# A change to a kernel

A Trainium2 kernel in raw Bass. Each change is traced through the code before it is run; then its result is given, and at the end why.

## The inputs

From the reference program:

~~~python
D_MODEL = 1024
BATCH = 1
SEQ = 512
DEPTH = 1
N_META = 16
BLOCK = 128
WINDOW = 128
PAD_FRONT = BLOCK - N_META
ATTN_HEADS = 8
ATTN_KV_HEADS = 2
HEAD_DIM = 64
ROPE_THETA = 10000.0
ATTN_Q_W = ATTN_HEADS * HEAD_DIM
ATTN_KV_W = ATTN_KV_HEADS * HEAD_DIM
GLA_HEADS = 4
GLA_KEY_DIM = 64
GLA_VAL_DIM = 128
GLA_K_W = GLA_HEADS * GLA_KEY_DIM
GLA_V_W = GLA_HEADS * GLA_VAL_DIM
GLA_GATE_RANK = 16
GLA_GATE_NORM = 16.0
GLA_CHUNK = 64
N_GROUPS = 4
EXPERTS_PER_GROUP = 8
EXPERT_TOP_K = 2
EXPERT_FF = 256
NORM_EPS = 1e-6
MASK_VALUE = -1e30
IN_WIDTHS = (ATTN_Q_W, ATTN_KV_W, ATTN_KV_W,
             GLA_K_W, GLA_K_W, GLA_V_W, GLA_V_W,
             GLA_GATE_RANK,
             D_MODEL, D_MODEL)
IN_TOTAL = sum(IN_WIDTHS)
kernel_name = "hybrid_swa_sink_gla_hmoe_meta"
_drawn_inputs = setup_inputs
def setup_inputs(seed: int = 0) -> dict:
    key = jax.random.key(seed)
    ks = jax.random.split(key, 20)
    f32 = jnp.float32
    def nrm(k, shape, scale):
        return jax.random.normal(k, shape, f32) * scale
    L = DEPTH
    E = EXPERTS_PER_GROUP
    return {
        "x": nrm(ks[0], (BATCH, SEQ, D_MODEL), 1.0),
        "meta_tokens": nrm(ks[1], (N_META, D_MODEL), 1.0),
        "norm1_w": 1.0 + nrm(ks[2], (L, D_MODEL), 0.02),
        "w_in": nrm(ks[3], (L, D_MODEL, IN_TOTAL), D_MODEL ** -0.5),
        "q_norm_w": 1.0 + nrm(ks[4], (L, HEAD_DIM), 0.02),
        "k_norm_w": 1.0 + nrm(ks[5], (L, HEAD_DIM), 0.02),
        "attn_sinks": nrm(ks[6], (L, ATTN_HEADS), 0.5),
        "gla_gate_up": nrm(ks[7], (L, GLA_GATE_RANK, GLA_K_W), GLA_GATE_RANK ** -0.5),
        "gla_gate_bias": nrm(ks[8], (L, GLA_K_W), 0.02),
        "gla_norm_w": 1.0 + nrm(ks[9], (L, GLA_VAL_DIM), 0.02),
        "w_attn_branch": nrm(ks[10], (L, ATTN_Q_W, D_MODEL), ATTN_Q_W ** -0.5),
        "w_gla_branch": nrm(ks[11], (L, GLA_V_W, D_MODEL), GLA_V_W ** -0.5),
        "w_out": nrm(ks[12], (L, D_MODEL, D_MODEL), D_MODEL ** -0.5),
        "norm2_w": 1.0 + nrm(ks[13], (L, D_MODEL), 0.02),
        "router_group": nrm(ks[14], (L, D_MODEL, N_GROUPS), D_MODEL ** -0.5),
        "router_expert": nrm(ks[15], (L, N_GROUPS, D_MODEL, E), D_MODEL ** -0.5),
        "expert_w_gate": nrm(ks[16], (L, N_GROUPS, E, D_MODEL, EXPERT_FF), D_MODEL ** -0.5),
        "expert_w_up": nrm(ks[17], (L, N_GROUPS, E, D_MODEL, EXPERT_FF), D_MODEL ** -0.5),
        "expert_w_down": nrm(ks[18], (L, N_GROUPS, E, EXPERT_FF, D_MODEL), EXPERT_FF ** -0.5),
    }
def setup_inputs(seed=0):
    import zlib
    import numpy as np
    out = dict(_drawn_inputs(seed))
    spreads = {}
    factors = {'q_norm_w': 8.0,
     'k_norm_w': 7.59,
     'attn_sinks': 8.0,
     'gla_gate_bias': 7.129,
     'gla_norm_w': 3.216,
     'norm2_w': 2.89}
    for name, (base, spread) in spreads.items():
        noise = np.random.default_rng([zlib.crc32(name.encode()), seed]).standard_normal(out[name].shape)
        drawn = base * np.exp(spread * noise) if base else spread * noise
        out[name] = __import__('jax').numpy.asarray(drawn.astype(out[name].dtype))
    for name, factor in factors.items():
        out[name] = (out[name] * factor).astype(out[name].dtype)
    return out
~~~

## The kernel

This version passes the check below. Parts that the changes do not touch are left out, as marked.

~~~python
from contextlib import ExitStack
import numpy as np
import concourse.bass as bass
from concourse import mybir
F32 = mybir.dt.float32
F32R = mybir.dt.float32r
BF16 = mybir.dt.bfloat16
U32 = mybir.dt.uint32
I32 = mybir.dt.int32
ALU = mybir.AluOpType
ACT = mybir.ActivationFunctionType
AX = mybir.AxisListType
D = 1024
T = 512
P = 128
NB = T // P
KT = D // P
NM = 16
XC = NM + T
HQ, HKV, DH = 8, 2, 64
GH, GK, GV = 4, 64, 128
GC = 64
NCH = T // GC
RANK = 16
NG, EPG, FF = 4, 8, 256
NE = NG * EPG
EPS = 1e-6
SCALE = DH ** -0.5
NEG = -1e30
CW = 256
SLOT = 64
PAIRS = NE // 2
BODIES = PAIRS // 2
RING = 5
ZERO_AT = 6
ROW_BODIES = (4, 5)
ROW_GROUP = 2
STAGES = 3
ADDED = BODIES - len(ROW_BODIES)
PART = 32
PARTS = (0, 2, 3, 5)
PACK = PART + NM
GU_BANK = (0, 1)
H_BANK = 5
FIRST_H_BANKS = (3, 7)
DOWN_BANKS = ((4, 5), (6, 7))
ROWS_BANKS = (0, 1, 3, 2)
W_BANK = 2
SCATTER_BANKS = (4, 7, 5, 6)
LATE_BANKS = (4, 7, 0, 6)
LAST_BANKS = (0, 1, 2, 3, 4, 5, 6, 7)
PICK_BANKS = (1, 2, 3, 5)
TOTAL_BANK = 0
QA, KA, QG, KG, VG, RG, GD, GA, GG = 0, 512, 768, 1024, 1280, 1792, 2304, 2320, 3344
LOGITS = 2 * NG + NE
WO = 22
KW = P + NM
CST = {}
_o = 0
for _n, _w in (("ident", 128), ("mask", 288), ("cc", NB * DH), ("ss", NB * DH), ("ccm", DH), ("ssm", DH),
               ("slots", SLOT), ("pad", LOGITS), ("att_mask", 128), ("tok", NB + 1), ("copies", 128), ("own_head", HQ)):
    CST[_n] = (_o, _o + _w)
    _o += _w
NCST = _o
def shape_tables():
    c = np.zeros((P, NCST + T), np.float32)
    c[:, NCST:] = np.arange(T, dtype=np.float32) - 2 * T
    def put(name, value):
        a, b = CST[name]
        c[:value.shape[0], a:b] = value.reshape(value.shape[0], -1)
    i, j = np.arange(P)[:, None], np.arange(P)[None, :]
    put("ident", np.eye(P, dtype=np.float32))
    prev = np.where(j > i, 0.0, NEG)
# ... lines 74 to 77 left out
    def angles(pos):
        a = pos.astype(np.float32)[..., None] * inv
        return (np.concatenate([np.cos(a), np.cos(a)], -1), np.concatenate([-np.sin(a), np.sin(a)], -1))
    cc, ss = angles(NM + np.arange(T).reshape(NB, P).T)
# ... lines 82 to 86 left out
    put("slots", np.tile(np.arange(1, SLOT + 1, dtype=np.float32), (P, 1)))
# ... lines 88 to 91 left out
    put("tok", np.concatenate([np.tile(np.arange(NB, dtype=np.float32) * P - 2 * T, (P, 1)), i.astype(np.float32)], 1))
    put("copies", (np.arange(NM)[:, None] == j % NM).astype(np.float32))
    heads = np.arange(HQ)[None, :]
    put("own_head", (i // NM == 2 * (heads % 4) + heads // 4).astype(np.float32))
    return c
class Banks:
    def __init__(self, tiles, full, free, families):
        self.tiles, self.full, self.free, self.families = tiles, full, free, families
        self.uses = [0] * len(tiles)
        self.turn = {f: 0 for f in families}
        self.where = {}
    def take(self, pe, family, name):
        ring = self.families[family]
        b = ring[self.turn[family] % len(ring)]
        self.turn[family] += 1
        if self.uses[b]:
            pe.wait_ge(self.free[b], self.uses[b])
        self.uses[b] += 1
        self.where[name] = (b, self.uses[b])
        return self.tiles[b]
    def done(self, name):
        return self.full[self.where[name][0]]
    def filled(self, name):
        b, n = self.where[name]
        return self.full[b], n
    def get(self, name):
        return self.tiles[self.where[name][0]]
    def read(self, name):
        return self.free[self.where[name][0]]
    def emptied(self, name):
        b, n = self.where[name]
        return self.free[b], n
def weight_chunks():
    out = [("gd", GD, RANK, KT), ("qg", QG, CW, KT), ("kg", KG, CW, KT), ("vg", VG, CW, KT), ("vg", VG + CW, CW, KT),
           ("kva", KA, CW, KT), ("qa", QA, CW, KT), ("qa", QA + CW, CW, KT), ("rg", RG, CW, KT), ("rg", RG + CW, CW, KT)]
    for q in range(4):
        out += [("ga", GA + q * CW, CW, KT), ("gg", GG + q * CW, CW, KT)]
    for half in range(2):
        out += [("wg", half * 512, 512, 4), ("wa", half * 512, 512, 4)]
    out += [("wo", q * CW, CW, KT) for q in range(4)]
    return out
CHUNKS = weight_chunks()
NCHUNK = len(CHUNKS)
EARLY_DMAS = 2
CONST_DMAS = 18
def split_buffer(c):
    return c % 2 if c < WO else (2, 3, 0, 1)[c - WO]
def last_unit(c):
    kind = CHUNKS[c][0]
    if kind in ("gd", "kg", "vg", "kva"):
        return ("unit", c, "m")
    return ("unit", c, 1 if kind in ("qg", "ga", "gg") else 3)
# ... lines 144 to 165 left out
    def product(n):
        b, i = pairs[n]
        return [("PV", b, i)] + ([("onorm", b)] if i == 3 else [])
# ... lines 169 to 205 left out
SCHEDULE = schedule()
HI_ORDER = [step[1] for step in SCHEDULE if step[0] in ("prep", "hi")]
LO_ORDER = [step[1] for step in SCHEDULE if step[0] in ("prep", "lo")]
RG_ORDER = [step[1:] for step in SCHEDULE if step[0] == "unit" and CHUNKS[step[1]][0] == "rg"]
def layer_kernel(nc, x, meta_tokens, norm1_w, w_in, q_norm_w, k_norm_w, attn_sinks, gla_gate_up, gla_gate_bias,
                 gla_norm_w, w_attn_branch, w_gla_branch, w_out, norm2_w, router_rows, norm2_rows,
                 expert_w_gate, expert_w_up, expert_w_down, table, triangle, rows_hbm, out):
    with ExitStack() as ctx:
        def sb(name, shape, dt=F32):
            return ctx.enter_context(nc.sbuf_tensor(name, shape, dt))
        def sem(name):
            return ctx.enter_context(nc.semaphore(name))
        h = sb("h", [P, NB, D])
        cst = sb("cst", [P, NCST])
# ... lines 220 to 233 left out
        def C(name, rows=P):
            a, b = CST[name]
            return cst[0:rows, a:b]
# ... lines 237 to 241 left out
        def at(name, offset, shape, dt=F32):
            size = int(np.prod(shape[1:])) * 4
            assert offset + size <= arena_size, (name, offset, size, arena_size)
            return nc.alloc_sbuf_tensor_at(name, shape, dt, offset=arena_start + offset)
# ... lines 246 to 251 left out
        G = 82 * K1
# ... lines 253 to 278 left out
        Q = G + 64 * K1 + 256
# ... lines 280 to 282 left out
        Y = Q + 8 * K1
# ... lines 284 to 296 left out
        def more(name, shape, dt=F32):
            t = at(name, place[0], shape, dt)
            place[0] += (int(np.prod(shape[1:])) * (2 if dt == BF16 else 4) + 31) // 32 * 32
            return t
# ... lines 301 to 327 left out
        WE = arena_size - 96 * K1
# ... lines 329 to 331 left out
        group = more("group", [P, NB, 4, NG])
# ... lines 333 to 338 left out
        n_round = more("n_round", [P, 12])
        rounds_i = more("rounds_i", [P, 1], I32)
# ... lines 341 to 344 left out
        y_no = more("y_no", [P, PAIRS], U32)
        back_no = more("back_no", [P, 2, NB], U32)
        flags = logits[:, :, 0:NE]
        spare = C("mask")
        y_name = spare[:, 0:PAIRS]
        row_name = spare[:, PAIRS:2 * PAIRS]
        back_name = spare[:, 2 * PAIRS:2 * PAIRS + 3 * NB].rearrange("p (c b) -> p c b", b=NB)
        member = spare[:, 2 * PAIRS + 3 * NB:2 * PAIRS + 4 * NB]
        last_round = spare[:, 2 * PAIRS + 4 * NB:2 * PAIRS + 4 * NB + 1]
# ... lines 354 to 368 left out
        y_hbm = nc.dram_tensor("y_hbm", (2 * T, D), F32, kind="Internal").ap()
# ... lines 370 to 376 left out
        def view(t, rows, groups):
            return t[0:rows, 0:groups * DH].rearrange("p (g d) -> p g d", d=DH)
        tiles = [ctx.enter_context(nc.psum_tensor(f"bank{i}", [P, 512], F32)) for i in range(8)]
# ... lines 380 to 425 left out
        s_pe = sem("tensor_chain")
        s_dve = sem("vector_chain")
        s_act = sem("scalar_chain")
        s_pool = sem("gpsimd_chain")
# ... lines 430 to 439 left out
        s_choice = sem("experts_chosen")
        s_rounds = sem("rounds_known")
        s_rank = sem("ranks_moved")
        s_rowhi = sem("rows_hi")
# ... lines 444 to 447 left out
        def sem2(name):
            return [sem(f"{name}{i}") for i in range(2)]
# ... lines 450 to 475 left out
        def w_source(c):
            kind, c0, n, kt = CHUNKS[c]
            if kind == "wa":
                return w_attn_branch[0, :, c0:c0 + n].rearrange("(k p) n -> p k n", p=P)
            if kind == "wg":
                return w_gla_branch[0, :, c0:c0 + n].rearrange("(k p) n -> p k n", p=P)
            if kind == "wo":
                return w_out[0, :, c0:c0 + n].rearrange("(k p) n -> p k n", p=P)
            return w_in[0, :, c0:c0 + n].rearrange("(p k) n -> p k n", k=KT)
        def w_view(t, c):
            kind, c0, n, kt = CHUNKS[c]
            return t[:, 0:kt * n].rearrange("p (k n) -> p k n", k=kt)
        def split(t, c, own):
            return own if c == 0 else w_view(t[split_buffer(c)], c)
        def raw_view(c):
            if c in (WO, WO + 1):
                return w_view(wo_raw[c - WO], c)
            return w_view(wraw[c % 2], c)
        def hi_count(c):
            return HI_ORDER.index(c) + 1
        def lo_count(c):
            return LO_ORDER.index(c) + 1
        def by_block(t):
            return t.rearrange("p (b t) -> p b t", b=NB)
        def by_chunk(b):
            return h[:, b, :].rearrange("p (c k) -> p k c", k=KT)
        def q_heads(b, g):
            return q_tok[:, b, :].rearrange("p (i g d) -> p g i d", g=2, d=DH)[:, g, :, :]
        def keys(b):
            return (max(b - 1, 0) * KW, KW + P if b else KW)
        def head_before(n, k):
            m = n - k
            return (m // 8, m % 8 // 2, m % 2)
        def chain(eng, s):
            count = [0]
            def link(ins):
                count[0] += 1
                ins.then_inc(s, 1)
                eng.wait_ge(s, count[0])
            return link
        def chunks_of(t):
            return t[:, :, :].rearrange("p j (c t) -> p (j c) t", t=GC)
        q0, k0 = q_norm_w[0, :], k_norm_w[0, :]
        hh = DH // 2
        consts = [(cst[:, 0:P], table[:, 0:P]), (norm1_1[:, :], norm1_w), (cst[:, P:], table[:, P:NCST]),
                  (norm1[:, :], norm1_w[0].rearrange("(p k) -> p k", k=KT)),
                  (norm2[:, :], norm2_w[0].rearrange("(p k) -> p k", k=KT)),
                  (qk_w[:, 0, :], q0.partition_broadcast(P)),
                  (qk_w[:, 1, 0:hh], q0[hh:DH].partition_broadcast(P)),
                  (qk_w[:, 1, hh:DH], q0[0:hh].partition_broadcast(P)),
# ... lines 526 to 532 left out
                  (k_tok[:, 0, :], triangle)]
        assert len(consts) == CONST_DMAS
        def slots(j, s):
            c = 32 * (j % 2) + 16 * s
            return tiles[W_BANK][:, c:c + 10]
        def ring_loads(n, e):
            return 32 * (n * len(range(e % RING, NE, RING)) + e // RING + 1)
        def direct(r, i):
            return r * ADDED + sum(1 for k in range(i) if k not in ROW_BODIES)
        def scatter_bank(i, u):
            if i + 1 == BODIES:
                return tiles[LAST_BANKS[u]]
            return tiles[LATE_BANKS[u % 4] if i + 2 == BODIES else SCATTER_BANKS[u % 4]]
        def hidden_bank(s, i):
            if i == 0:
                return tiles[FIRST_H_BANKS[s]][:, 0:2 * P]
            return tiles[H_BANK][:, s * 2 * P:(s + 1) * 2 * P]
        block = ctx.enter_context(nc.Block())
        @block.tensor
        def _(pe):
            def mm3(ps, lhi, llo, rhi, rlo, kt):
                for k in range(kt):
                    nc.tensor.matmul(ps, lhi(k), rhi(k), start=(k == 0), stop=False)
                    nc.tensor.matmul(ps, lhi(k), rlo(k), start=False, stop=False)
                    last = nc.tensor.matmul(ps, llo(k), rhi(k), start=False, stop=(k == kt - 1))
                return last
            def mm_packed(ps, packed, rhi, rlo):
                for k in range(KT):
                    nc.tensor.matmul(ps, packed[:, k, :], rhi(k), start=(k == 0), stop=False)
                    last = nc.tensor.matmul(ps, packed[:, k, :], rlo(k), start=False, stop=(k == KT - 1))
                return last
            link = chain(pe, s_pe)
            def cols(t, a, b):
                return lambda k: t[:, k, a:b]
            def tokens(t, b):
                return lambda k: t[:, b, k, :]
# ... lines 569 to 785 left out
                        nc.tensor.matmul(ps[:, 0:width], q, k, start=True, stop=True).then_inc(banks.done(("S", b, i, j)), 1)
# ... lines 787 to 889 left out
            def oh(j, s, b):
                return onehot[j % 2][:, b, s * P:(s + 1) * P]
            def slot_matmul(s, j, a, z):
                for b in range(NB):
                    last = nc.tensor.matmul(slots(j, s)[:, a:z], oh(j, s, b), info[:, b, 2 * j + s, a:z],
                                            start=(b == 0), stop=(b == NB - 1))
                return last
            pe.wait_ge(banks.free[DOWN_BANKS[1][0]], banks.uses[DOWN_BANKS[1][0]])
            pe.wait_ge(s_rounds, 1)
            rounds = pe.value_load(rounds_i[0:1, 0:1], min_val=1, max_val=T // SLOT)
            with pe.Fori(0, rounds) as r:
                def slot_values(j):
                    for s in range(2):
                        pe.wait_ge(s_oh[s], r * BODIES + j + 1)
                        slot_matmul(s, j, 0, 10).then_inc(s_tkm[s], 1)
                def row_transposes(j, sides=(0, 1)):
                    for s in sides:
                        pe.wait_ge(s_xg[s], 16 * (r * BODIES + j))
                        for half in range(2):
                            g = 2 * s + half
                            if j == BODIES:
                                pe.wait_ge(s_add[ROWS_BANKS[g]], direct(r, BODIES) * 2)
                            for k in range(4):
                                c = (4 * half + k) * P
                                last = nc.tensor.transpose(tiles[ROWS_BANKS[g]][:, k * P:(k + 1) * P], xg[:, s, c:c + P], ident)
                            last.then_inc(s_xt[g], 1)
                def expert_gate_up(i, s, part):
                    for k in range(4 * part, 4 * part + 4):
                        for j in range(2):
                            last = nc.tensor.matmul(tiles[GU_BANK[s]][j * SLOT:(j + 1) * SLOT, :].rearrange("p (f n) -> p f n", f=2),
                                                    xgT[:, k, s * P + j * SLOT:s * P + (j + 1) * SLOT],
                                                    w_ring[(4 * i + 2 * s + j) % RING][:, :, k * FF:(k + 1) * FF],
                                                    start=(k == 0), stop=(k == KT - 1))
                    return last
                def hidden_transposes(s, i):
                    for f in range(2):
                        last = nc.tensor.transpose(hidden_bank(s, i)[:, f * P:(f + 1) * P], hg[s][:, f:FF:2], ident)
                    last.then_inc(s_hTm[s], 1)
                def expert_down(s, half):
                    for f in range(2):
                        for j in range(2):
                            last = nc.tensor.matmul(tiles[DOWN_BANKS[s][half]][j * SLOT:(j + 1) * SLOT, :],
                                                    hT[s][:, f, j * SLOT:(j + 1) * SLOT],
                                                    wd[s][j][:, f, half * 512:(half + 1) * 512],
                                                    start=(f == 0), stop=(f == 1))
                    return last
                def last_scatter(i, n):
                    def add_rows(u, s):
                        b, half = u // 2, u % 2
                        for part in (y_hi, y_lo):
                            last = nc.tensor.matmul(tiles[LAST_BANKS[u]][:, :], onehotT[i % 2][s][:, b, :],
                                                    part[s][:, half * 512:(half + 1) * 512], start=(s == 0 and part is y_hi),
                                                    stop=(s == 1 and part is y_lo))
                        if s == 1:
                            last.then_inc(s_sc[u % 4], 1)
# ... lines 945 to 968 left out
                def hidden(i, n, sides=(0, 1)):
                    for s in sides:
                        pe.wait_ge(s_hg[s], n + 1)
                        hidden_transposes(s, i)
                def down(i, n):
                    for s in range(2) if i else ():
                        pe.wait_ge(s_hT[s], n + 1)
                    for s in range(2):
                        pe.wait_ge(s_hT[s], n + 1)
                        pe.wait_ge(s_add[s], 2 * direct(r, i) + 1)
                        pe.wait_ge(s_add[s + 2], 2 * direct(r, i) + 1)
                        if i - 1 in ROW_BODIES:
                            pe.wait_ge(s_yhi[s], 2 * n)
                        pe.wait_ge(s_wd[s], 32 * n + 32)
                        expert_down(s, 0)
                        expert_down(s, 1).then_inc(s_down[s], 1)
# ... lines 985 to 1060 left out
        def _(sp):
            def load_w(c):
                if c in (WO, WO + 1):
                    sp.wait_ge(*banks.filled(("oT", NB - 1)))
                    sp.dma_start(raw_view(c), w_source(c)).then_inc(s_wo[c - WO], 16)
                    return
                if c >= 2:
                    sp.wait_ge(s_lo, lo_count(c - 4 if c > WO else c - 2))
                sp.dma_start(raw_view(c), w_source(c)).then_inc(s_w[c % 2], 16)
# ... lines 1070 to 1087 left out
            def rows_of(w, e, **by):
                return w[0].rearrange("g e a n -> (g e) a n")[e, :, :].rearrange(by.pop("as_"), **by)
            def load_gate(e, both=True):
                sp.dma_start(w_ring[e % RING][:, 0, :].rearrange("p (k n) -> p k n", k=KT),
                             rows_of(expert_w_gate, e, as_="(p k) n -> p k n", p=P)).then_inc(s_ring[e % RING], 16)
                if both:
                    load_up(e)
            def load_up(e):
                sp.dma_start(w_ring[e % RING][:, 1, :].rearrange("p (k n) -> p k n", k=KT),
                             rows_of(expert_w_up, e, as_="(p k) n -> p k n", p=P)).then_inc(s_ring[e % RING], 16)
            def load_down(pair, slots=(0, 1)):
                for j in slots:
                    sp.dma_start(wd[pair % 2][j][:, :, :],
                                 rows_of(expert_w_down, 2 * pair + j, as_="(p k) n -> p k n", p=P)).then_inc(s_wd[pair % 2], 16)
            def pair_next(pair):
                return [e for e in (2 * pair + RING, 2 * pair + RING + 1) if e < NE]
            def next_gate_up(pair, n, between=()):
                sp.wait_ge(s_gu[pair % 2], n + pair // 2 + 1)
                for e in pair_next(pair):
                    load_gate(e)
                    for done in between:
                        next_down(done, n)
                    between = ()
            def next_down(pair, n):
                sp.wait_ge(s_down[pair % 2], n + pair // 2 + 1)
                load_down(pair + 2)
# ... lines 1114 to 1132 left out
            def store_rows(b):
                sp.wait_ge(s_xs_loc[b], 1)
                sp.dma_start(rows_hbm[b * P:(b + 1) * P, :], xs[b % 2][:, :]).then_inc(s_xsd[b], 16)
# ... lines 1136 to 1152 left out
            rest_of_round(0)
            sp.wait_ge(s_rounds, 1)
            rounds = sp.value_load(rounds_i[0:1, 0:1], min_val=1, max_val=T // SLOT)
            with sp.If(rounds > 1):
# ... lines 1157 to 1171 left out
        def _(act):
# ... lines 1173 to 1176 left out
            def squares(src, rows, width):
                if norms[0]:
                    act.wait_ge(s_mean2, norms[0])
                norms[0] += 1
                nc.scalar.activation(n_sq[0:rows, 0:width], src, ACT.Square).then_inc(s_square, 1)
            def scaled_rows(b):
                if b >= 2:
                    act.wait_ge(s_xsd[b - 2], 16)
                act.wait_ge(s_r2, b + 1)
                nc.scalar.activation(xs[b % 2][:, :].rearrange("p (k c) -> p c k", k=KT),
                                     h[:, b, :].rearrange("p (c k) -> p c k", k=KT), ACT.Copy,
                                     scale=b1[:, b, 5:6]).then_inc(s_xs_loc[b], 1)
            def exps(b):
                act.wait_ge(s_rdiff, b + 1)
                nc.scalar.activation(group[:, b, 3, :], logits[:, b, 0:NG], ACT.Exp, scale=b1[:, b, 5:6], bias=b1[:, b, 6:7],
                                     accum_out=b1[:, b, 8:9]).then_inc(s_rexp, 1)
                nc.scalar.activation(b1[:, b, 9:10], b1[:, b, 7:8], ACT.Exp, scale=b1[:, b, 5:6]).then_inc(s_rexp, 1)
# ... lines 1194 to 1402 left out
            act.wait_ge(s_rexp, 2 * NB)
            nc.scalar.activation(group[:, NB - 1, 3, 0:1], b1[:, NB - 1, 9:10], ACT.Silu)
            act.wait_ge(s_rounds, 1)
            rounds = act.value_load(rounds_i[0:1, 0:1], min_val=1, max_val=T // SLOT)
            with act.Fori(0, rounds) as r:
                def hidden_out(s, i, n):
                    act.wait_ge(s_hTm[1 if i else s], n + 1)
                    nc.scalar.activation(hT[s][:, :, :].rearrange("p f t -> p (f t)"),
                                         hidden_bank(s, i), ACT.Copy).then_inc(s_hT[s], 1)
                def high_rows(i, n):
                    rows = y_rows[ROW_BODIES.index(i)] if i in ROW_BODIES else y_hi
                    if i - 1 == ROW_BODIES[-1]:
                        act.wait_ge(s_ysc, (r + 1) * (32 * len(ROW_BODIES)))
                    for s in range(2):
                        act.wait_ge(s_down[s], n + 1)
                        for half in range(2):
                            nc.scalar.activation(rows[s][:, half * 512:(half + 1) * 512],
                                                 tiles[DOWN_BANKS[s][half]][:, :], ACT.Copy).then_inc(s_yhi[s], 1)
# ... lines 1421 to 1426 left out
                        nc.scalar.activation(hs[s][:, :], tiles[GU_BANK[s]][:, 0:FF], ACT.Silu).then_inc(s_silu[s], 1)
                    if 2 <= i < BODIES - 1:
                        high_rows(i - 1, n - 1)
                    for s in range(2):
                        hidden_out(s, i, n)
                    if i == 0 or i + 1 == BODIES:
                        high_rows(i, n)
                for g in (1, 3):
                    act.wait_ge(s_xt[g], (r + 1) * BODIES + 1)
                    for k in range(4, KT):
                        last = nc.scalar.activation(xgT[:, k, g // 2 * P:(g // 2 + 1) * P],
                                                    tiles[ROWS_BANKS[g]][:, (k - 4) * P:(k - 3) * P], ACT.Copy, scale=norm2[:, k:k + 1])
                    last.then_inc(s_xgT[g], 1)
        @block.vector
        def _(dve):
            link = chain(dve, s_dve)
            norms = [0]
            def norm_mean(src, rows, groups, width):
                norms[0] += 1
                c0 = 8 * (norms[0] % 2)
                mean = stat[0:rows, c0:c0 + groups]
                dve.wait_ge(s_square, norms[0])
                if norms[0] > 2:
                    dve.wait_ge(s_norm, norms[0] - 2)
                link(nc.vector.tensor_reduce(mean, src, AX.X, ALU.add))
                nc.vector.tensor_scalar(mean, mean, 1.0 / width, EPS,
                                        ALU.mult, ALU.add).then_inc(s_mean2, 1)
            nc.vector.memset(stat[:, :], 1.0).then_inc(s_set, 1)
            nc.vector.memset(ones[:, :].bitcast(F32), 1.0).then_inc(s_ones, 1)
            for t in (gdp, xpm):
                nc.vector.memset(t[:, :, NM:PART].bitcast(F32), 0.0).then_inc(s_ones, 1)
            nc.vector.memset(minus_half[:, :], -0.5).then_inc(s_set, 1)
            def tt(o, a, b, op):
                return link(nc.vector.tensor_tensor(o, a, b, op))
            def bc(t, shape, axis=2):
                return t.unsqueeze(axis).to_broadcast(shape)
            def first_of(n, limit, hits, count, out):
                link(nc.vector.tensor_tensor_scan(count, ones[:, 0:n].bitcast(F32), hits, 0.0, ALU.mult, ALU.add))
                link(nc.vector.scalar_tensor_tensor(out, count, limit, hits, ALU.is_le, ALU.mult))
            def weigh(b):
                dve.wait_ge(s_rexp, 2 * b + 2)
# ... lines 1468 to 1474 left out
                link(nc.vector.tensor_tensor_scan(flags[:, b, :], ones[:, 0:NE].bitcast(F32), chosen[:, b, :].bitcast(F32), 0.0,
                                                  ALU.mult, ALU.add))
                link(nc.vector.tensor_scalar(info[:, b, :, 8:10], flags[:, b, :].rearrange("p (r j) -> p r j", j=2), 1.5, None,
                                             ALU.is_gt))
                parts = info[:, b, :, 2:8].rearrange("p r (j t) -> p r j t", t=3)
# ... lines 1480 to 1484 left out
            def row_number(j, m, s):
                dve.wait_ge(s_seen[s], m + 1)
                for k in range(2):
                    dve.wait_ge(s_tkm[k], m + 1)
                p = 2 * j + s
                nc.vector.tensor_scalar(row_name[:, p:p + 1], slots(j, s)[:, 0:1], slots(j, s)[:, 1:2], None, ALU.add).then_inc(s_block[s], 1)
                dve.wait_ge(s_block[s], m + 1)
                nc.vector.tensor_scalar(row_no[:, p:p + 1], row_name[:, p:p + 1], 2.0 * T, None, ALU.add).then_inc(s_idx[s], 1)
            for step in SCHEDULE:
                kind = step[0]
# ... lines 1495 to 1526 left out
                elif kind == "xm" and step[1] == 0:
# ... lines 1528 to 1530 left out
                    dve.wait_ge(s_rstd, NB + 1)
                    nc.vector.tensor_scalar(xm[:, :], xm[:, :], rstd[0:NM, NB:NB + 1], None, ALU.mult).then_inc(s_xr, 1)
                elif kind == "xm":
                    dve.wait_ge(s_const, (CONST_DMAS - EARLY_DMAS) * 16)
# ... lines 1535 to 1585 left out
                elif kind == "z":
                    dve.wait_ge(s_const, (CONST_DMAS - EARLY_DMAS) * 16)
                    nc.vector.tensor_scalar(nsinks[:, :], sinks[:, :], -1.0, None, ALU.mult).then_inc(s_set, 1)
                    for j in range(2):
                        dve.wait_ge(*banks.filled(("z", j)))
# ... lines 1591 to 1733 left out
                elif kind == "route":
# ... lines 1735 to 1745 left out
                    link(nc.vector.max(out=group_max[:, b, :], in_=logits[:, b, 0:2 * NG]))
                    link(nc.vector.tensor_scalar(group[:, b, 0, :], gl, group_max[:, b, 0:1], None, ALU.is_equal))
                    first_of(NG, 1.0, group[:, b, 0, :], group[:, b, 1, :], group[:, b, 2, :])
                    link(nc.vector.tensor_scalar(group[:, b, 0, :], group[:, b, 2, :], 2.0e38, -1.0e38, ALU.mult, ALU.add))
                    tt(in_group[:, b, :].rearrange("p (g e) -> p g e", g=NG), el, bc(group[:, b, 0, :], [P, NG, EPG]), ALU.min)
                    link(nc.vector.max(out=best[:, b, :], in_=in_group[:, b, :]))
                    link(nc.vector.tensor_scalar(e_tmp[:, b, :], in_group[:, b, :], best[:, b, 1:2], None, ALU.is_equal))
                    link(nc.vector.tensor_scalar(b1[:, b, 6:7], best[:, b, 0:1], best[:, b, 1:2], 1.0, ALU.is_equal, ALU.add))
                    first_of(NE, b1[:, b, 6:7], e_tmp[:, b, :], rank[:, b, :], second[:, b, :])
                    nc.vector.scalar_tensor_tensor(chosen[:, b, :], in_group[:, b, :], best[:, b, 1:2], second[:, b, :],
# ... lines 1756 to 1762 left out
                elif kind == "pick":
# ... lines 1764 to 1774 left out
                    nc.vector.tensor_tensor(onehot_r[:, b, :].rearrange("p (e t) -> p e t", e=4),
                                            C("slots").unsqueeze(1).to_broadcast(full), bc(rank[:, b, 0:4], full),
                                            ALU.is_equal).then_inc(s_ohr, 1)
                elif kind == "rowlo":
                    b = step[1]
                    dve.wait_ge(s_rowhi, b + 1)
                    nc.vector.scalar_tensor_tensor(mlo[:, b, :, :], by_chunk(b), b1[:, b, 5:6], mhi[:, b, :, :].bitcast(F32),
                                                   ALU.mult, ALU.subtract).then_inc(s_rowlo, 1)
            def build_onehot(j, s):
                full = [P, NB, 2, SLOT]
                nc.vector.tensor_tensor(onehot[j % 2][:, :, s * P:(s + 1) * P].rearrange("p b (e t) -> p b e t", e=2),
                                        C("slots").unsqueeze(1).unsqueeze(1).to_broadcast(full),
                                        rank[:, :, 4 * j + 2 * s:4 * j + 2 * s + 2].unsqueeze(3).to_broadcast(full),
                                        ALU.is_equal).then_inc(s_oh[s], 1)
            dve.wait_ge(s_ranked, NB + 1)
            link(nc.vector.tensor_reduce(n_round[:, 0:1], tiles[TOTAL_BANK][:, 0:NE], AX.X, ALU.max))
            link(nc.vector.tensor_scalar(n_round[:, 4:4 + T // SLOT], C("slots")[:, 0:T // SLOT], float(SLOT), n_round[:, 0:1],
                                         ALU.mult, ALU.is_lt))
            link(nc.vector.tensor_reduce(n_round[:, 1:2], n_round[:, 4:4 + T // SLOT], AX.X, ALU.add))
            nc.vector.tensor_scalar(rounds_i[:, :], n_round[:, 1:2], 1.0, None, ALU.add).then_inc(s_rounds, 1)
            for s in range(2):
                for g in range(2):
                    dve.wait_ge(s_pick[g], 1)
                    picked = tiles[PICK_BANKS[g]][:, :].rearrange("p (k t) -> p k t", k=2)[:, :, s * P:(s + 1) * P]
                    last = nc.vector.tensor_tensor(xgT[:, 2 * g:2 * g + 2, s * P:(s + 1) * P], picked,
                                                   bc(norm2[:, 2 * g:2 * g + 2], [P, 2, P]), ALU.mult)
                last.then_inc(s_xgT[2 * s], 1)
            weigh(NB - 2)
            weigh(NB - 1)
            tok = C("tok")
            link(nc.vector.scalar_tensor_tensor(back_name[:, 2, :], group[:, :, 2, ROW_GROUP], -4.0 * T, tok[:, 0:NB],
                                                ALU.mult, ALU.add))
            for c in range(2):
                link(nc.vector.tensor_scalar(back_name[:, c, :], back_name[:, 2, :], tok[:, NB:NB + 1], (14.0 + c) * T,
                                             ALU.add, ALU.add))
            dve.wait_ge(s_rounds, 1)
            rounds = dve.value_load(rounds_i[0:1, 0:1], min_val=1, max_val=T // SLOT)
            with dve.Fori(0, rounds) as r:
                def slot_weights(j):
                    if j <= 1:
                        dve.wait_ge(s_pwm, r + 1)
                    for s in range(2):
                        if j:
                            row_number(j, r * BODIES + j, s)
                        else:
                            link(nc.vector.tensor_scalar(row_name[:, s:s + 1], slots(0, s)[:, 0:1], slots(0, s)[:, 1:2], None, ALU.add))
                        dve.wait_ge(s_idx[s], r * BODIES + j + 1)
                        if j in ROW_BODIES:
                            p = 2 * j + s
                            for half in range(2):
                                rows = slice(half * SLOT, (half + 1) * SLOT)
                                placed = nc.vector.scalar_tensor_tensor(y_name[rows, p:p + 1], slots(j, s)[rows, 8 + half:9 + half],
                                                                        float(T), row_name[rows, p:p + 1], ALU.mult, ALU.add)
                                link(placed)
                            link(nc.vector.tensor_scalar(y_no[:, p:p + 1], y_name[:, p:p + 1], 2.0 * T, None, ALU.add))
                        for half in range(2):
                            rows = slice(half * SLOT, (half + 1) * SLOT)
                            last = nc.vector.tensor_reduce(pair_w[rows, 2 * j + s:2 * j + s + 1],
                                                           slots(j, s)[rows, 2 + 3 * half:5 + 3 * half], AX.X, ALU.add)
                    last.then_inc(s_pw, 1)
                def rows_weighted(j, parts=range(4)):
                    for g in parts:
                        s, half = g // 2, g % 2
                        dve.wait_ge(s_xt[g], r * BODIES + j + 1)
                        nc.vector.tensor_tensor(xgT[:, 4 * half:4 * half + 4, s * P:(s + 1) * P],
                                                tiles[ROWS_BANKS[g]][:, :].rearrange("p (k t) -> p k t", k=4),
                                                bc(norm2[:, 4 * half:4 * half + 4], [P, 4, P]), ALU.mult).then_inc(s_xgT[g], 1)
                def next_onehots(j):
                    for s in range(2):
                        if j == 2:
                            dve.wait_ge(s_pwm, r + 1)
                        else:
                            dve.wait_ge(s_tkm[s], r * BODIES + max(j - 1, 1))
                    for s in range(2):
                        build_onehot(j, s)
                def onehot_rows(j):
                    for s in range(2):
                        p = 2 * j + s
                        nc.vector.tensor_scalar(onehotT[j % 2][s][:, :, :].rearrange("p b t -> p (b t)"), row_names,
                                                row_name[:, p:p + 1], None, ALU.is_equal).then_inc(s_ohT[s], 1)
                def rows_back_known():
                    link(nc.vector.tensor_scalar(last_round[:, :], n_round[:, 1:2], 0.0, None, ALU.is_equal))
                    link(nc.vector.tensor_scalar(n_round[:, 1:2], n_round[:, 1:2], -1.0, None, ALU.add))
                    link(nc.vector.tensor_scalar(member[:, :], group[:, :, 2, ROW_GROUP], last_round[:, 0:1], None, ALU.mult))
                    link(nc.vector.tensor_scalar(last_round[:, :], last_round[:, :], -8.0 * T, None, ALU.mult))
                    link(nc.vector.tensor_scalar(back_no[:, :, :], back_name[:, 0:2, :], last_round[:, 0:1], None, ALU.add))
                def add_back(part):
                    for q in range(4 * part, 4 * part + 4):
                        k, b = q % STAGES, q // 2
                        dve.wait_ge(s_back[k], 16 * (r * len(range(k, 2 * NB, STAGES)) + q // STAGES + 1))
                        dve.wait_ge(s_backadd, r * (2 * NB) + q + 1)
                        nc.vector.scalar_tensor_tensor(h[:, b, :], back[k][:, :], member[:, b:b + 1], h[:, b, :],
                                                       ALU.mult, ALU.add).then_inc(s_backadd, 1)
                def low_rows(n, sides=(0, 1)):
                    for s in sides:
                        for half in range(2):
                            cols_ = slice(half * 512, (half + 1) * 512)
                            dve.wait_ge(s_yhi[s], 2 * n + half + 1)
                            last = nc.vector.tensor_tensor(y_lo[s][:, cols_], tiles[DOWN_BANKS[s][half]][:, :],
                                                           y_hi[s][:, cols_].bitcast(F32), ALU.subtract)
                        last.then_inc(s_ylo[s], 1)
                def rows_added(i):
                    for k in range(4):
                        dve.wait_ge(s_add[k], 2 * direct(r, i) + 1)
                def add_rows(i):
                    for u in range(8):
                        b, half = u // 2, u % 2
                        cols_ = slice(half * 512, (half + 1) * 512)
                        dve.wait_ge(s_sc[u % 4], 2 * direct(r, i) + u // 4 + 1)
                        if u == 0:
                            rows_added(i)
                        if u == 0 and i + 2 >= BODIES:
                            dve.wait_ge(s_backadd, r * (2 * NB) + 4 * (i + 3 - BODIES) + 1)
                        nc.vector.tensor_tensor(h[:, b, cols_], h[:, b, cols_], scatter_bank(i, u)[:, :],
                                                ALU.add).then_inc(s_add[u % 4], 1)
# ... lines 1890 to 1894 left out
                for i in range(BODIES):
                    n = r * BODIES + i
                    dve.wait_ge(s_pw, n + 1)
                    for s in range(2):
                        if s == 1 and i + 1 == BODIES:
                            dve.wait_ge(s_ysc, (r + 1) * (32 * len(ROW_BODIES)))
                            low_rows(n - 1)
                            rows_added(i - 1)
# ... lines 1903 to 1906 left out
                    if i == 0:
# ... lines 1908 to 1910 left out
                        low_rows(n, (0,))
                    elif 2 <= i < BODIES - 1 and i - 1 not in ROW_BODIES:
                        low_rows(n - 1)
                    if i + 1 < BODIES:
                        rows_weighted(i + 1, (2, 3, 0, 1) if i == 1 else range(4))
                    if i == 0:
                        low_rows(n, (1,))
                    if i >= 1 and i - 1 not in ROW_BODIES:
                        add_rows(i - 1)
                    if i + 1 == BODIES:
                        rows_added(i)
                        add_back(1)
                    elif i == ROW_BODIES[0]:
                        rows_back_known()
                    if i >= 1 and i + 2 < BODIES:
# ... lines 1926 to 1928 left out
                            row_number(0, n + 1, k)
                    if i >= 1 and i + 3 < BODIES:
                        next_onehots(i + 3)
                    elif i + 3 == BODIES:
                        for s in range(2):
                            dve.wait_ge(s_tkm[s], r * BODIES + BODIES - 1)
                        nc.vector.tensor_scalar(rank[:, :, :], rank[:, :, :], -float(SLOT), None, ALU.add).then_inc(s_rank, 1)
                        dve.wait_ge(s_rank, r + 3)
                        for s in range(2):
                            build_onehot(0, s)
                    if i + 1 < BODIES and i + 1 not in ROW_BODIES:
                        onehot_rows(i + 1)
                low_rows(r * BODIES + BODIES - 1)
                add_rows(BODIES - 1)
                rows_weighted(BODIES, (0, 2))
        @block.gpsimd
        def _(pool):
            link = chain(pool, s_pool)
            norms = [0]
            def tt(o, a, b, op=ALU.mult):
                return nc.gpsimd.tensor_tensor(o, a, b, op)
            def rms(rows, groups):
                norms[0] += 1
                c0 = 8 * (norms[0] % 2)
                pool.wait_ge(s_mean2, norms[0])
                tt(rstd[0:rows, 0:groups], stat[0:rows, c0:c0 + groups], minus_half[0:rows, 0:groups], ALU.pow)\
                    .then_inc(s_norm, 1)
                pool.wait_ge(s_norm, norms[0])
            def rope(x_, cosw, sinw, xn, t, dst, rows, groups, done, count):
                hh = DH // 2
                rms(rows, groups)
                link(tt(xn, x_, rstd[0:rows, 0:groups].unsqueeze(2).to_broadcast([rows, groups, DH])))
                tt(t[:, :, 0:hh], xn[:, :, hh:DH], sinw[:, :, 0:hh])
                link(tt(t[:, :, hh:DH], xn[:, :, 0:hh], sinw[:, :, hh:DH]))
                link(tt(xn, xn, cosw))
                tt(dst, xn, t, ALU.add).then_inc(done, 1)
                pool.wait_ge(done, count)
            nc.gpsimd.memset(gdT[:, :], 1.0).then_inc(s_set2, 1)
            nc.gpsimd.memset(kvm[:, P:2 * P], 0.0).then_inc(s_set2, 1)
# ... lines 1968 to 2048 left out
            def gather(j, s, m):
                pool.wait_ge(s_idx[s], m + 1)
                tt(pause[:, 1 + s:2 + s], pause[:, 0:1], pause[:, 0:1], ALU.add).then_inc(s_seen[s], 1)
                nc.gpsimd.indirect_dma_start(out=xg[:, s, :], out_offset=None, in_=rows_hbm,
                                             in_offset=bass.IndirectOffsetOnAxis(ap=row_no[:, 2 * j + s:2 * j + s + 1], axis=0),
                                             bounds_check=T - 1, oob_is_err=False).then_inc(s_xg[s], 16)
            pool.wait_ge(s_tri, 3)
            for b in range(NB):
                pool.wait_ge(s_xsd[b], 16)
            pool.wait_ge(s_rounds, 1)
            rounds = pool.value_load(rounds_i[0:1, 0:1], min_val=1, max_val=T // SLOT)
            with pool.Fori(0, rounds) as r:
                def scatter_rows(i):
                    for s in range(2):
                        pool.wait_ge(s_pw, r * BODIES + i + 1)
                        pool.wait_ge(s_yhi[s], r * (2 * BODIES) + 2 * i + 2)
                        c = 11 + 2 * ROW_BODIES.index(i) + s
                        tt(pause[:, c:c + 1], pause[:, 0:1], pause[:, 0:1], ALU.add)
                        nc.gpsimd.indirect_dma_start(out=y_hbm, out_offset=bass.IndirectOffsetOnAxis(ap=y_no[:, 2 * i + s:2 * i + s + 1], axis=0),
                                                     in_=y_rows[ROW_BODIES.index(i)][s][:, :], in_offset=None,
                                                     bounds_check=2 * T - 1, oob_is_err=False).then_inc(s_ysc, 16)
                def rows_back():
                    pool.wait_ge(s_ysc, (r + 1) * (32 * len(ROW_BODIES)))
                    pool.wait_ge(s_pw, r * BODIES + ROW_BODIES[0] + 3)
                    for q in range(2 * NB):
                        k = q % STAGES
                        pool.wait_ge(s_backadd, r * (2 * NB) + max(q - STAGES + 2, 1))
                        tt(pause[:, 15 + q:16 + q], pause[:, 0:1], pause[:, 0:1], ALU.add)
                        nc.gpsimd.indirect_dma_start(out=back[k][:, :], out_offset=None, in_=y_hbm,
                                                     in_offset=bass.IndirectOffsetOnAxis(ap=back_no[:, q % 2, q // 2:q // 2 + 1], axis=0),
                                                     bounds_check=2 * T - 1, oob_is_err=False).then_inc(s_back[k], 16)
# ... lines 2080 to 2093 left out
_INS = ["x", "meta_tokens", "norm1_w", "w_in", "q_norm_w", "k_norm_w", "attn_sinks", "gla_gate_up", "gla_gate_bias",
        "gla_norm_w", "w_attn_branch", "w_gla_branch", "w_out", "norm2_w", "router_rows", "norm2_rows",
        "expert_w_gate", "expert_w_up", "expert_w_down"]
def lay_out(inputs):
    inputs = {k: np.asarray(v) for k, v in inputs.items()}
    rows = np.zeros((P, KT, LOGITS), np.float32)
    rows[:, :, 0:NG] = inputs["router_group"][0].reshape(KT, P, NG).transpose(1, 0, 2)
    rows[:, :, 2 * NG:] = inputs["router_expert"][0].reshape(NG, KT, P, EPG).transpose(2, 1, 0, 3).reshape(P, KT, NE)
    inputs["router_rows"] = rows
    inputs["norm2_rows"] = inputs["norm2_w"][0].reshape(KT, P).T
    return inputs
def kernel(**inputs):
# ... lines 2106 to 2110 left out
    for name in _INS:
        a = np.ascontiguousarray(inputs[name])
        arrays[f"in_{name}"] = a
        args.append(nc.dram_tensor(f"in_{name}", a.shape, mybir.dt.from_np(a.dtype), kind="ExternalInput").ap())
    table = shape_tables()
    arrays["table"] = table
    args.append(nc.dram_tensor("table", table.shape, F32, kind="ExternalInput").ap())
    arrays["triangle"] = np.triu(np.ones((P, P), np.float32), 1)
    args.append(nc.dram_tensor("triangle", (P, P), F32, kind="ExternalInput").ap())
    args.append(nc.dram_tensor("rows_hbm", (T, D), F32, kind="Internal").ap())
    args.append(nc.dram_tensor("out", (1, T, D), F32, kind="ExternalOutput").ap())
# ... lines 2122 to 2125 left out
~~~

## The check

Each version is built for the chip and then run in the instruction-level simulator with its race detector on. The run must end, and the outputs must be finite and agree with the reference within bounds. A version can fail by a data race, a semaphore race, a deadlock, NaN or inf, wrong values, a read of memory that it has not written, or a refusal by the build. The simulator fills memory that was never written with NaN and refuses most reads of bytes that still belong to an earlier tile. The race detector takes semaphore waits and drains, with what follows from them, as order. Queue order serves between TensorE's matmuls and transposes, except in the row-tile case below; on another engine it does not order a compute instruction's write after an earlier compute instruction's read, whatever the distance. It also counts as data races, when nothing orders them, two engines on one PSUM bank and 32-partition quadrant, reads included; two matmuls from different row tiles of one tiling mode into one bank and quadrant; and two Pool instructions in which different Q7 cores both read or both write the same 16 partitions, the cores being counted from each operand's start partition. A wait on an engine's compute instruction covers its earlier compute instructions. Most reads of SBUF or PSUM bytes last written under another tensor's name are refused, padding included.

## Change 1, to the kernel above

~~~diff
--- before.py
+++ after.py
@@ -1791,7 +1791,7 @@
             link(nc.vector.tensor_scalar(n_round[:, 4:4 + T // SLOT], C("slots")[:, 0:T // SLOT], float(SLOT), n_round[:, 0:1],
                                          ALU.mult, ALU.is_lt))
             link(nc.vector.tensor_reduce(n_round[:, 1:2], n_round[:, 4:4 + T // SLOT], AX.X, ALU.add))
-            nc.vector.tensor_scalar(rounds_i[:, :], n_round[:, 1:2], 1.0, None, ALU.add).then_inc(s_rounds, 1)
+            nc.vector.tensor_scalar(rounds_i[:, :], n_round[:, 1:2], 2.0, None, ALU.add).then_inc(s_rounds, 1)
             for s in range(2):
                 for g in range(2):
                     dve.wait_ge(s_pick[g], 1)
~~~

### Trace

1. One hunk. In the vector block, `rounds_i` becomes `n_round[:, 1:2] + 2.0` instead of `+ 1.0`. It touches `rounds_i` ([P, 1], int32), and through it the `rounds` register that each `value_load` takes. No shape, bank or semaphore is named differently.

2. How many rounds? `n_round[:, 4:12]` marks `64*k < n` for k = 1..8, where n is the fullest expert's count, and their sum is ceil(n/64) - 1. With n = 50 the sum is 0 and rounds go from 1 to 2; with n = 100, from 2 to 3. The limit `max_val=T // SLOT` is 8 and breaks only for n > 448. 512 tokens with two experts each give 1024 places over 32 experts, 32 on average, so 9 rounds are not expected. The fp32 to int32 write keeps its form.

3. Do the engines disagree on the trip count? Tensor, scalar, vector, gpsimd and sync each wait `s_rounds, 1` and load the same `rounds_i[0:1, 0:1]`. Semaphore targets carry r, for example `r * BODIES + j + 1`. Sync runs `rest_of_round(0)` and then `with sp.If(rounds > 1)`, so it has a branch for the extra round. Its body is left out, as are `first_outputs` and `rest_of_round`.

4. Which slots are filled in the extra round? Body 5 of round r does `rank -= 64`, guarded by `s_tkm` at `r*8 + 7`, and `dve.wait_ge(s_rank, r + 3)` follows. After ceil(n/64) rounds every rank is at most 0, while `C("slots")` starts at 1. All onehots are zero, so the slot matmuls give 0 in every column.

5. Are empty rows fetched from a bad address? Token names are stored minus 2T, so an empty slot has `row_name` 0 and `row_no` 0 + 1024. `bounds_check=T - 1, oob_is_err=False` drops it, and `xg` keeps earlier rows. A partly filled pair of the first round takes the same route. Left over rows are finite provided the initial contents were, and the new round adds no first read of its own to them.

6. What is added to `h`? `pair_w` sums zero columns, so it is 0. Names in `row_names` come from the table, -1024 to -513, and 0 matches none in `onehot_rows`. Both factors of the scatter are thus harmless, and `add_rows` adds 0 to `h`.

7. Row bodies 4 and 5: `y_name` is 0*T + 0 and `y_no` is 1024, beyond 2T - 1 = 1023, so nothing is scattered. The rows of `y_hbm` keep the values already written.

8. Could the gathered-back rows be added twice? For one needed round, round 0 has `n_round` 0, so `last_round` is 1 and members are added; then `n_round` becomes -1. In round 1 `is_equal 0.0` gives 0, `member` is 0 and `back_no` gets no -8T. A member's index is then (8 + c)T + token, beyond bounds, so `back` keeps finite rows, times 0. The last round is found by equality with the count itself, not with `rounds_i`, so the rows are added once.

9. Reused buffers. `y_rows` is rewritten in round 1 after scalar waited `s_ysc >= 64` at body 6 of round 0. `y_no` is rewritten after vector's wait on `s_ysc` at body 7. `back_no` and `member` are rewritten at body 4 of round 1, after `add_back` waited each `s_back` count, which covers the DMAs reading `back_no`.

10. Start of round 1: vector ends round 0 with `rows_weighted(BODIES, (0, 2))`, and scalar fills halves 1 and 3 after `s_xt[g] >= (r + 1)*8 + 1`. PE has `if j == BODIES` waiting `s_add` at `direct(r, 8)*2`, which is 12 for r = 0. Every round already prepares its successor this way, and the counts meet.

11. Does the extra round spoil the stores of `out`? Those lines are not printed, so their ordering against later `add_rows` cannot be checked here. The printed branch on `rounds > 1` shows that further rounds are provided for. Weight counts also scale: `s_wd` waits `32*n + 32`, and `load_down` follows `s_down`.

12. Weighing: the change costs a whole empty round and appears to add only zeros. The riskiest access is the extra round's `add_back`, closed by `ALU.is_equal` on the decremented `n_round`. The residual risk is the unseen sync and output code for a second round. No printed line leads to a fault, so a pass is forecast.

Verdict before the run: it passes the check (chance of passing: 77 in 100).

### Result

The version failed with a data race.

~~~text
RaceCondition: Single-core race (core 0)
READ(cst) without proper synchronization with prior op WRITE(cst) which is DVE instruction #836, but this READ is only synchronized with DVE instructions through #835.
Prior Instruction I-6821 : DVE TensorScalarPtr wait:S[row_numbers_ready0]>=R[DVE_tmp_6812] out=[dt.float32@cst_set+136:[[1429, 64], [1, 1]]] in=[dt.float32@bank2_set+8:[[512, 64], [1, 1]], 512, dt.float32@cst_set+152:[[1429, 64], [1, 1]]] op0=AluOpType.mult reverse0=False op1=AluOpType.add reverse1=False apply_transpose=False is_tensor_scalar_addr=False is_scalar_tensor_tensor=True is_tensor_tensor_scan=False negate_second_output=False  update:S[vector_chain]++1
Current Instruction I-6825 : DVE TensorScalarPtr wait:S[vector_chain]>=166 out=[dt.uint32@y_no_150_set+8:[[16, 128], [1, 1]]] in=[dt.float32@cst_set+136:[[1429, 128], [1, 1]], 1024] op0=AluOpType.add reverse0=False op1=AluOpType.bypass reverse1=False apply_transpose=False is_tensor_scalar_addr=False is_scalar_tensor_tensor=False is_tensor_tensor_scan=False negate_second_output=False  update:S[vector_chain]++1
~~~

## Trying a fix

Column 136 of `cst` is `y_name[:, 8]`: j = 4, s = 0. DVE #836 (I-6821) writes rows 0-63 of it; I-6825 reads all 128 into `y_no`. Between them stands only `vector_chain >= 166`, a constant: `chain` counts in Python, once per traced instruction, while `dve.Fori` repeats the body. In the second round that count was passed in the first, so the wait holds at once; the `s_idx` wait covers only through #835. The change to `2.0` sets this off by running round 1. A repair must make link targets grow with `r`, by a fixed number of links per round. Printed calls give likely 19; padding to 32 spares relying on left-out lines. Continuing `s_dve` needs no further semaphore; rebinding `link` also mends `row_name` and `rows_back_known`.

~~~diff
--- before.py
+++ after.py
@@ -37,4 +37,5 @@
 ROW_GROUP = 2
 STAGES = 3
+ROUND_LINKS = 32
 ADDED = BODIES - len(ROW_BODIES)
 PART = 32
@@ -507,10 +508,11 @@
             m = n - k
             return (m // 8, m % 8 // 2, m % 2)
-        def chain(eng, s):
-            count = [0]
+        def chain(eng, s, base=0, start=0):
+            count = [start]
             def link(ins):
                 count[0] += 1
                 ins.then_inc(s, 1)
-                eng.wait_ge(s, count[0])
+                eng.wait_ge(s, base + count[0])
+            link.count = count
             return link
         def chunks_of(t):
@@ -1810,5 +1812,7 @@
             dve.wait_ge(s_rounds, 1)
             rounds = dve.value_load(rounds_i[0:1, 0:1], min_val=1, max_val=T // SLOT)
+            links_before = link.count[0]
             with dve.Fori(0, rounds) as r:
+                link = chain(dve, s_dve, r * ROUND_LINKS, links_before)
                 def slot_weights(j):
                     if j <= 1:
@@ -1942,4 +1946,7 @@
                 add_rows(BODIES - 1)
                 rows_weighted(BODIES, (0, 2))
+                assert link.count[0] <= links_before + ROUND_LINKS
+                while link.count[0] < links_before + ROUND_LINKS:
+                    link(nc.vector.memset(n_round[:, 3:4], 0.0))
         @block.gpsimd
         def _(pool):
~~~

Each round now adds exactly 32 increments to `s_dve`, and the links of round r wait for 32*r more than those of round 0, so the read in round 1 follows both halves of `y_name`. The padding writes column 3 of `n_round`, which no printed line uses, each write waiting for the previous one. The small risk is a count above 32. The larger doubt is the rest of round 1 and the unprinted output stores, which the race hid. Chance of passing: 68 in 100.

The patched version passed the check.

The run confirms that round-dependent link targets remove the race and that the second round finishes with correct values; it was not run on a chip. The patch cures the fault and keeps `2.0`, at the price of padding writes whose values nothing printed reads. Their linked waits do order: at the end of each round they hold the vector queue until its earlier instructions have finished, and the run does not show whether another access relies on that. "Printed calls give likely 19" guesses how often left-out lines call `slot_weights`; the run shows no exact count, only that the assert's limit of 32 held. "Between them stands only `vector_chain >= 166`" leaves out the write of the other half and the linked wait of I-6821 itself, whose count is one lower and just as stale in round 1. "A repair must make link targets grow with `r`" is too strict, since a drain between the writes and the read would order this pair too.

## Why change 1 failed

The rule comes from `chain`: a target counted while the code is written stays fixed when `dve.Fori` repeats the body, so from the second trip it orders nothing unless the semaphore is reset. Before the change, likely, one trip protected these lines.

The Trainium skill (VectorE page) says a same-engine read-after-write without a semaphore can be stale on trn2. For the named pair, its held-instruction model (start quadrants 0, 2, 0) would likely order it; wrong output on a chip is unclear.

The trace in hindsight. Step 3 went wrong: "Semaphore targets carry r, for example `r * BODIES + j + 1`." One example was taken for all, though `slot_weights` and `rows_back_known` use `link` under `dve.Fori`. Writing round 1's wait beside the value of `s_dve` at the end of round 0 would have shown it already met.

Step 7 worked out the values of `y_name` and `y_no` for the empty round, the racing pair itself, without asking what ordered them. Step 8, and step 12 which rests on it, trusted the five linked operations of `rows_back_known` in round 1, whose waits are stale as well. Step 12's "No printed line leads to a fault" was false: the printed `link` lines of `slot_weights` do.

Step 10's "Every round already prepares its successor this way" and step 11's "further rounds are provided for" hold for the targets they name, which carry r, but are no proof for the `link` targets. The value arithmetic is supported in simulation by the patched version, which keeps the second round.

To carry over. When a change raises the trip count of a runtime loop, check every semaphore target in the body, helper waits included, for a term in the loop variable that grows by the increments of one trip; a target counted in Python that the first trip has met is already met from the second trip on unless the semaphore is reset. A wait for something that happens once, before the loop, may stay fixed.
